# A change to a kernel

A Trainium2 kernel in raw Bass. Each change is traced through the code before it is run; then its result is given, and at the end why.

## The inputs

From the reference program:

~~~python
D_MODEL = 1024
BATCH = 1
SEQ = 256
DEPTH = 2
N_EVEN = (DEPTH + 1) // 2
N_ODD = DEPTH // 2
NORM_EPS = 1e-6
HEAD_DIM = 64
ROPE_DIM = HEAD_DIM // 4
ROPE_THETA = 500000.0
MASK_NEG = -1e30
RWKV_HEADS = 8
RWKV_WIDTH = RWKV_HEADS * HEAD_DIM
RWKV_DECAY_RANK = 32
RWKV_A_RANK = 32
RWKV_GATE_RANK = 96
RWKV_GN_EPS = 64e-5
RWKV_COLS = 3 * RWKV_WIDTH + RWKV_DECAY_RANK + RWKV_A_RANK + RWKV_GATE_RANK
RWKV_SPLITS = [RWKV_WIDTH, 2 * RWKV_WIDTH, 3 * RWKV_WIDTH, 3 * RWKV_WIDTH + RWKV_DECAY_RANK, 3 * RWKV_WIDTH + RWKV_DECAY_RANK + RWKV_A_RANK]
NSA_Q_HEADS = 8
NSA_KV_HEADS = 2
NSA_GROUP = NSA_Q_HEADS // NSA_KV_HEADS
NSA_WIDTH = NSA_Q_HEADS * HEAD_DIM
NSA_KV_WIDTH = NSA_KV_HEADS * HEAD_DIM
NSA_COLS = NSA_WIDTH + 6 * NSA_KV_WIDTH + 3 * NSA_Q_HEADS
NSA_SPLITS = [NSA_WIDTH + i * NSA_KV_WIDTH for i in range(7)]
CMP_BLOCK = 32
CMP_STRIDE = 16
CMP_HIDDEN = 2 * HEAD_DIM
SLC_BLOCK = 64
SLC_TOPN = 16
SLC_Q_CHUNK = 64
WINDOW = 512
WIN_BLOCK = 128
~~~

The reference program's inputs, by name, type and shape:

~~~text
x: float32 [1, 256, 1024]
norm_mix: float32 [2, 1024]
norm_ffn: float32 [2, 1024]
norm_final: float32 [1024]
hyb_w_in: float32 [1, 1024, 3000]
hyb_w_out: float32 [1, 1024, 1024]
rwkv_mu: float32 [1, 1696]
rwkv_w0: float32 [1, 512]
rwkv_w_up: float32 [1, 32, 512]
rwkv_a0: float32 [1, 512]
rwkv_a_up: float32 [1, 32, 512]
rwkv_g_up: float32 [1, 96, 512]
rwkv_k_k: float32 [1, 512]
rwkv_k_a: float32 [1, 512]
rwkv_r_k: float32 [1, 8, 64]
rwkv_gn_w: float32 [1, 512]
rwkv_gn_b: float32 [1, 512]
nsa_pe_k: float32 [1, 32, 64]
nsa_w1_k: float32 [1, 2048, 128]
nsa_b1_k: float32 [1, 128]
nsa_w2_k: float32 [1, 128, 64]
nsa_pe_v: float32 [1, 32, 64]
nsa_w1_v: float32 [1, 2048, 128]
nsa_b1_v: float32 [1, 128]
nsa_w2_v: float32 [1, 128, 64]
ssm_w_in: float32 [1, 1024, 5152]
ssm_conv_w: float32 [1, 4, 3072]
ssm_conv_b: float32 [1, 3072]
ssm_dt_bias: float32 [1, 32]
ssm_a_log: float32 [1, 32]
ssm_d: float32 [1, 32]
ssm_norm_w: float32 [1, 2048]
ssm_w_out: float32 [1, 2048, 1024]
moe_wg: float32 [2, 1024, 4]
moe_bg: float32 [2, 4]
moe_we: float32 [2, 1024, 32]
moe_be: float32 [2, 32]
moe_w_gate: float32 [2, 32, 1024, 512]
moe_w_up: float32 [2, 32, 1024, 512]
moe_w_down: float32 [2, 32, 512, 1024]
~~~

## The kernel

This version passes the check below. Parts that the changes do not touch are left out, as marked.

~~~python
import math
import numpy as np
import concourse.bass as bass
from concourse import mybir
from contextlib import ExitStack
F32 = mybir.dt.float32
F32R = mybir.dt.float32r
U32 = mybir.dt.uint32
I32 = mybir.dt.int32
ALU = mybir.AluOpType
ACT = mybir.ActivationFunctionType
AX = mybir.AxisListType
P = 128
D = 1024
SEQ = 256
HALVES = SEQ // P
KD = D // P
BANK = 512
NEG = -1e30
HEADS, HD = 8, 64
RW = HEADS * HD
W_RANK, A_RANK, G_RANK = 32, 32, 96
RWKV_COLS = 3 * RW + W_RANK + A_RANK + G_RANK
KV = 2
GQ = HEADS // KV
# ... lines 26 to 29 left out
NCMP, CBLK, CSTR = 15, 32, 16
# ... lines 31 to 33 left out
GROUPS = 4
# ... lines 35 to 39 left out
CAP, CAP_S = 64, 32
# ... lines 41 to 44 left out
FIXED = -(-NSLOT // CHUNKS)
BIG = 10
OVER = FIXED + 16
OVER_RING = 2
FIRST_KEY = 16384.0
def columns(spec):
    at, out = 0, {}
    for name, n in spec:
        out[name] = (at, n)
# ... lines 54 to 66 stand in the diff
                       ("ssm_d", DI // P), ("ssm_norm", DI // P),
                       ("rb0", 1), ("rb1", 1)])
ROWS, NROWS = columns([("mix0", D), ("ffn0", D), ("mix1", D), ("ffn1", D), ("final", D), ("gn_w", RW),
                       ("gn_b", RW), ("dt_bias", MH), ("a_log", MH)])
def shape_tables():
    c = np.zeros((P, NCONST), np.float32)
    def put(name, v):
        at, n = CONST[name]
        c[:, at:at + n] = v.reshape(P, n)
    i = np.arange(P)
    put("ident", np.eye(P))
    put("before", (i[:, None] < i[None, :]).astype(np.float32))
    put("upto", (i[:, None] <= i[None, :]).astype(np.float32))
    put("ones", np.ones((P, P)))
    head = np.arange(HEADS)
    put("headones", (i[:, None] // HD == np.arange(2)[None, :]).astype(np.float32))
    put("headsum", np.stack([head[None, :] == 2 * m + i[:, None] // HD for m in range(4)], 1).astype(np.float32))
    spread = np.zeros((P, 4, P), np.float32)
    for m in range(4):
        spread[:HEADS, m, :] = head[:, None] == 2 * m + i[None, :] // HD
    put("headspread", spread)
    loc, pos = i[:, None] % CHK, np.arange(CHK)
    put("ident64", (loc == pos[None, :]).astype(np.float32))
    put("strict_upto", np.concatenate([loc < pos[None, :], loc <= pos[None, :]], 1).astype(np.float32))
    put("slots", np.tile(np.arange(P) % CAP, (P, 1)))
    put("slots_s", np.tile(np.arange(P) % CAP_S, (P, 1)))
    e = np.arange(EXPERTS)
    put("key", np.tile(np.maximum(FIXED - e, 0) * FIRST_KEY - e, (P, 1)))
    put("scankeep", np.tile((np.arange(SEQ) % CHK != 0), (P, 1)))
    put("causal", np.concatenate([np.zeros((P, P)), np.where(i[None, :] <= i[:, None], 0, NEG)], 1))
    tok = i[:, None] + P * np.arange(HALVES)[None, :]
    end = np.arange(NCMP) * CSTR + CBLK - 1
    put("cmpok", (end[None, None, :] <= tok[:, :, None]).astype(np.float32))
    inv = np.power(np.float32(500000.0), -np.arange(ROPE_HALF, dtype=np.float32) * np.float32(2.0 / 16))
    ang = tok[:, :, None].astype(np.float32) * inv
    put("cos", np.cos(ang)), put("sin", np.sin(ang))
    cang = np.zeros((P, ROPE_HALF), np.float32)
    cang[:NCMP] = end[:, None].astype(np.float32) * inv
    put("ccos", np.cos(cang)), put("csin", np.sin(cang))
# ... lines 106 to 111 stand in the diff
    def __init__(self, key, new):
        self.key, self.n, self.new = key, 0, new
    def one(self, mark=None):
        self.n += 1
        if mark is not None:
            assert mark not in self.new, mark
            self.new[mark] = (self.key, self.n)
        return 1
def build(nc, a, known, new):
    ctx = ExitStack()
    sem = lambda name: ctx.enter_context(nc.semaphore(name))
    pe_done, act_done, dve_done, pool_done = sem("pe_done"), sem("act_done"), sem("dve_done"), sem("pool_done")
    sems = {"pe": pe_done, "act": act_done, "dve": dve_done, "pool": pool_done}
    E = {k: Count(k, new) for k in sems}
    PE, AC, DV, PO = E["pe"], E["act"], E["dve"], E["pool"]
    def at(*mark):
        who, n = known.get(mark, ("pe", 1))
        return sems[who], n
# ... lines 130 to 132 left out
    bank = [ctx.enter_context(nc.psum_tensor(f"bank{i}", [P, BANK], F32)) for i in range(4)]
# ... lines 134 to 137 left out
    def C(name, rows=P):
        o, n = CONST[name]
        return cst[0:rows, o:o + n] if o < SHARED else cst_hyb[0:rows, o - SHARED:o - SHARED + n]
    def FT(name, rows=P):
        o, n = FEAT[name]
        return feat[0:rows, o:o + n]
    def row_src(name):
        o, n = ROWS[name]
        return a["rows"][0:1, o:o + n].to_broadcast([P, n])
    turn = {"n": {}, "at": {}, "last": [None] * 8}
    def take(pe, *job, pool=tuple(range(8))):
        n = turn["n"].get(pool, 0)
        turn["n"][pool] = n + 1
        b = pool[n % len(pool)]
        if turn["last"][b] is not None:
            pe.wait_ge(*at("read", *turn["last"][b]))
        turn["last"][b] = job
        new[("bank",) + job] = ("pe", b)
        return bank[b]
    def bank_of(*job):
        return bank[known.get(("bank",) + job, ("pe", 0))[1]]
# ... lines 159 to 172 left out
    def norm_act(act, tag, junk, ss, std):
        from_sums = tag in ("mix1", "final")
        for t in (1, 0) if from_sums else (0, 1):
# ... lines 176 to 181 left out
            nc.scalar.activation(std[:, t:t + 1], ss[:, t:t + 1], ACT.Sqrt, scale=1.0 / D, bias=eps_n[:, 0:1]).then_inc(
                act_done, AC.one(("std", tag, t)))
    def norm_dve(dve, tag, std, rstd, hg, turns=True):
# ... lines 185 to 194 left out
        for t in range(HALVES):
# ... lines 196 to 200 left out
            if turns:
                nc.vector.tensor_scalar(diag[:, t, :], C("ident"), rstd[:, t:t + 1], None, ALU.mult).then_inc(
# ... lines 203 to 215 left out
    def turn_act(act, tag, dst, tiles):
        for t in range(HALVES):
            for q in range(tiles // 4):
                act.wait_ge(*at("turn", tag, t, q))
                nc.scalar.copy(dst[:, 4 * q:4 * q + 4, t * P:(t + 1) * P],
                               bank_of("turn", tag, t, q)[:, :].rearrange("p (k t) -> p k t", k=4)).then_inc(
                    act_done, AC.one(("read", "turn", tag, t, q)))
    s_ld = {n: sem("ld_" + n) for n in ("x", "small", "gain", "w0", "w1", "w2", "par", "nsaw", "wj", "out", "rw", "ident")}
# ... lines 224 to 248 left out
    ux = Area(AREA)("ux", [P, HALVES, KD, P])
# ... lines 250 to 253 left out
    hg_, uT_ = hg_("hg", [P, HALVES, D]), uT_("uT", [P, KD, SEQ])
# ... lines 255 to 272 left out
    wdt = Area(moe.at)("wdt", [P, KD, MH])
    sel = moe("sel", [P, HALVES, 2, CAP])
    gain = Area(moe.at + 4 * 2 * KD * CAP_S)("gain", [P, D])
    xg = moe("xg", [P, 2, KD, CAP])
    selw = moe("selw", [P, HALVES, 2, P])
    selT = moe("selT", [P, 2, SEQ])
    rw = Area(moe.at)("rw", [P, KD, LW])
# ... lines 280 to 303 left out
    def chunk_at(n):
        s, i = divmod(n, CHUNKS)
# ... lines 306 to 321 left out
    def main_piece(layer, s, c):
        n = unit_of(s, c)
        landed, count = LANDED[layer, n]
        return n % NSLOT, raw_main[landed], count
    hyb = Area(AREA)
    R4 = lambda name: hyb(name, [P, 4, SEQ])
    nsac = hyb("nsac", [P, HALVES, 4 * HD])
    zlo, lo3 = hyb("zlo", [P, 2, SEQ + 1]), hyb("lo3", [P, 2, SEQ])
# ... lines 330 to 336 stand in the diff
    par = hyb("par", [P, 4 * RW])
    hyb_fed = int((hyb.at - 2 * 4 * RW - AREA) // SLOT_BYTES)
    rn = hyb("rn", [HEADS, SEQ])
    rkw = hyb("rkw", [P, 4, 2])
    qT = hyb("qT", [P, 4, SEQ])
    kT = hyb("kT", [P, 2, KV, SEQ])
    cmpv = hyb("cmpv", [NCMP, KV, HD])
    kcT = hyb("kcT", [P, KV, NCMP])
    cpen = hyb("cpen", [P, HALVES, NCMP])
    pc = hyb("pc", [P, 2, HALVES, 4, NCMP])
# ... lines 347 to 365 left out
    gate = hyb("gate", [P, HALVES, RW])
    uT = hyb("uT", [P, KD, SEQ])
    qk = hyb("qk", [P, HALVES, 2 * HEADS, HD])
    bon = hyb("bon", [P, HALVES, HEADS])
    st8 = hyb("st8", [P, HALVES, HEADS])
    hyb_half = hyb.slots()
    mixr = hyb("mixr", [P, HALVES, RW])
# ... lines 373 to 378 stand in the diff
    w1 = front[:, :].rearrange("p (l m) -> p l m", m=P)
    ar = front[:, 0:2 * D].rearrange("p (c x s) -> p c x s", c=4, x=2)
    vt = front[:, 2 * D:3 * D].rearrange("p (t d) -> p t d", t=HALVES)
    kt = front[:, 3 * D:4 * D].rearrange("p (t d) -> p t d", t=HALVES)
    pre = flat(uT[:, 0:4, :], "k", "t").rearrange("p (t d) -> p t d", t=HALVES)
    SL = HALVES * HEADS
    ring_ = flat(wr[:, :, :, :], "g", "k", "n")
# ... lines 386 to 396 left out
    S = dd[:, :, :].rearrange("p j (c s) -> p j c s", c=4)
# ... lines 398 to 402 left out
    pcT = flat(mixr[0:NCMP, :, :], "t", "d").rearrange("p (n s) -> p n s", s=P)
# ... lines 404 to 414 left out
    UNITS = [(t, br, g) for t in range(HALVES) for br in range(2) for g in range(KV)]
# ... lines 416 to 419 left out
    at64 = lambda q: slice(CHK * q, CHK * q + CHK)
    head = lambda e, c: slice((2 * c + e) * HD, (2 * c + e + 1) * HD)
    chunk = lambda t, q: slice(t * P + CHK * q, t * P + CHK * (q + 1))
    tok = lambda t: slice(t * P, (t + 1) * P)
    with nc.Block(name="hyb", no_gpsimd_drain=True) as block:
        @block.sync
        def _(sp):
# ... lines 427 to 445 left out
            for x, n in enumerate("kv"):
                load(sp, "nsaw", w1[HD * x:HD * x + HD, :, :], a["nsa_w1_" + n][0].rearrange("(l d) m -> d l m", d=HD))
# ... lines 448 to 466 left out
        def _(dve):
# ... lines 468 to 473 left out
            def shifted(g, j):
# ... lines 475 to 478 left out
                for c in (c0, c0 + 1):
                    go(V.scalar_tensor_tensor(out=zz[:, c, :], in0=zz[:, c, :], scalar=FT("mu")[:, c:c + 1],
                                              in1=z[:, c, 1:SEQ + 1], op0=ALU.mult, op1=ALU.add), "zz", c)
            def shifted_lo(i, n, mu):
                dve.wait_ge(*at("read", "lo", i))
                did(V.tensor_tensor(lo3[0:n, i, :], zlo[0:n, i, 0:SEQ], zlo[0:n, i, 1:SEQ + 1], ALU.subtract))
                go(V.scalar_tensor_tensor(out=lo3[0:n, i, :], in0=lo3[0:n, i, :], scalar=FT(mu, n),
# ... lines 486 to 493 left out
            def scores(i):
# ... lines 495 to 498 left out
                mask = C("causal")[:, P:2 * P] if t == 0 else C("causal")
# ... lines 500 to 521 left out
            def compressed_turned(t):
                if t:
                    dve.wait_ge(*at("oc", 0))
                for e in range(2):
                    dve.wait_ge(*at("pcT", t, e))
                    go(V.tensor_copy(pcT[:, 4 * e:4 * e + 4, :],
                                     bank_of("pcT", t, e)[0:NCMP, :].rearrange("p (n s) -> p n s", n=4)),
                       "read", "pcT", t, e)
            def compressed_out(t):
                dve.wait_ge(*at("oc", t))
                did(V.tensor_tensor(otmp[:, :].rearrange("p (n i) -> p n i", i=HD),
                                    bank_of("oc", t)[:, :].rearrange("p (n i) -> p n i", i=HD),
                                    rep(gv[:, t, :, 0], HD, 2), ALU.mult), "read", "oc", t)
                did(V.tensor_tensor(mixn[:, t, :], mixn[:, t, :], otmp[:, :], ALU.add), "cmpout", t)
            nc.vector.memset(eps_n[:, 0:1], 1e-6)
            nc.vector.memset(eps_n[:, 1:2], GN_EPS)
# ... lines 538 to 543 stand in the diff
            norm_dve(dve, "mix0", std, rstd, u)
            dve.wait_ge(s_ld["small"], 48)
            ok = C("cmpok").rearrange("p (t n) -> p t n", t=HALVES)
            go(V.tensor_scalar(cpen[:, :, :], ok, 1.0, 1e30, ALU.subtract, ALU.mult))
            did(V.tensor_tensor(rkw[:, :, :], rep(C("headones"), 4), rep(FT("r_k"), 2, 2), ALU.mult), "rkw")
            dve.wait_ge(*at("read", "nsa", 1, 1))
            trig = [rep(C(n).rearrange("p (t d) -> p t d", t=HALVES), 2 * HEADS, 2) for n in ("cos", "sin")]
            rope(qk[:, :, :, :], *trig,
# ... lines 552 to 554 left out
            for g in range(KV):
                for half in range(2):
                    go(V.tensor_tensor(blk[:, 16 * half:16 * half + 16, g * NCMP:(g + 1) * NCMP],
                                       cT[:, g, 16 * half:16 * half + 16 * NCMP].rearrange("d (n b) -> d b n", b=16),
                                       rep(pe_[:, 16 * half:16 * half + 16], NCMP, 2), ALU.add), "blk", g, half)
# ... lines 560 to 562 left out
            for x in range(2):
                dve.wait_ge(*at("hsg", x))
                go(V.tensor_tensor(hid[:, x, :], hid[:, x, :], hsg[:, x, :], ALU.mult), "hid", x)
            shifted(NK, 1)
            dve.wait_ge(dve_done, DV.n)
            go(V.tensor_tensor(kk[:, :, :], k4, rep(FT("k_k"), SEQ, 2), ALU.mult))
            dve.wait_ge(*at("cmp"))
            go(V.tensor_copy(cmpk[:, :, :, :], rep(bank_of("cmp")[0:NCMP, 0:2 * HD].rearrange(
                "p (g d) -> p g d", g=KV), 2, 2)))
            did(V.tensor_copy(cmpv[:, :, :], bank_of("cmp")[0:NCMP, 2 * HD:4 * HD].rearrange("p (g d) -> p g d", g=KV)),
                "read", "cmp")
            ctrig = [rep(C(n, NCMP), 2 * KV) for n in ("ccos", "csin")]
            rope(cmpk[:, :, :, :].rearrange("p g x d -> p (g x) d"), *ctrig,
                 [crp[:, i, :].rearrange("p (n d) -> p n d", d=ROPE_HALF) for i in range(4)], "crope")
            for c in range(4):
                dve.wait_ge(*at("dcy", c))
                go(V.tensor_tensor_scan(cum[:, c, :], C("scankeep"), dcy[:, c, :], 0.0, ALU.mult, ALU.add))
# ... lines 580 to 584 left out
            go(V.tensor_copy(kcT[:, :, :], bank_of("kcT")[:, 0:KV * NCMP].rearrange("p (g n) -> p g n", g=KV)),
# ... lines 586 to 588 left out
            did(V.scalar_tensor_tensor(out=kp[:, :, :], in0=amt[:, :, :], scalar=-1.0, in1=rep(FT("k_a"), SEQ, 2),
# ... lines 590 to 596 left out
            for e in range(2):
                dve.wait_ge(*at("sc", e))
                for t in range(HALVES):
                    go(V.scalar_tensor_tensor(out=pc[:, e, t], in0=bank_of("sc", e)[
                        :, 4 * NCMP * t:4 * NCMP * (t + 1)].rearrange("p (m c) -> p m c", m=4), scalar=SCALE,
# ... lines 602 to 605 left out
            go(V.tensor_tensor(pcs, pcs, rep(cmx[:, :], NCMP, 2), ALU.subtract), "cexp_in")
# ... lines 607 to 621 left out
            go(V.tensor_copy(scl[:, :, :], dd[:, :, :].rearrange("p c (j s) -> p c j s", s=CHK)[:, :, :, CHK - 1]),
# ... lines 623 to 626 left out
            did(V.tensor_tensor(pcs, pcs, rep(cmx[:, :], NCMP, 2), ALU.mult))
# ... lines 628 to 633 left out
            lev0, levT = C("lev0"), C("levT").rearrange("p (l s) -> p l s", s=CHK)
            pair = C("strict_upto").rearrange("p (x s) -> p x s", x=2)
            for e in range(2):
                dve.wait_ge(*at("nn", e))
                go(V.tensor_tensor(split(tri)[:, :, e],
                                   bank_of("nn", e)[:, :].rearrange("p (t c s) -> p t c s", t=HALVES, c=4),
                                   rep(rep(lev0, 4), HALVES), ALU.mult), "read", "nn", e)
            dve.wait_ge(dve_done, DV.n)
            go(V.tensor_tensor(tri, tri, rep(C("ident64"), SL), ALU.add), "tri0")
# ... lines 643 to 651 left out
            go(V.tensor_tensor(lv[:, 1], nrb[:, :, 0, :], rep(levT[:, 1], SL), ALU.mult), "lvl", 1)
            did(V.tensor_tensor(triT, nrb[:, :, 0, :], rep(levT[:, 0], SL), ALU.mult))
            go(V.tensor_tensor(triT, triT, rep(C("ident64"), SL), ALU.add), "triT0")
# ... lines 655 to 661 left out
            def masked(l):
                if l > 1:
                    dve.wait_ge(*at("prod", l - 1, 1))
                go(V.tensor_tensor(lv[:, (l + 1) % 2], nrb[:, :, 0, :], rep(levT[:, l + 1], SL), ALU.mult),
                   "lvl", l + 1)
            def grown(l):
                for g in range(2):
                    for name, dst in (("dT", tri), ("dTT", triT)):
# ... lines 670 to 673 left out
                        go(V.tensor_tensor(sl, bank_of(name, l, g)[:, :].rearrange("p (c s) -> p c s", s=CHK), sl,
# ... lines 675 to 718 left out
            new[("read", "g", 0)] = new[("S", 1)]
            def maps(j):
                dve.wait_ge(*at("qm", j))
                both = bank_of("qm", j)[:, :].rearrange("p (c x s) -> p c x s", c=4, x=2)
                if j < NCHK - 1:
                    go(V.tensor_tensor(mt[:, j - 1], both[:, :, 1, :], rep(C("ident64"), 4), ALU.add), "mt", j)
                go(V.tensor_tensor(qt[:, j], both[:, :, 0, :], ar[:, :, 1, CHK * j:CHK * (j + 1)], ALU.add), "qt", j)
                new[("read", "qm", j)] = ("dve", DV.n)
# ... lines 727 to 731 left out
                did(V.tensor_tensor(S[:, j + 1], gs[:, j - 1], rep(scl[:, :, j], HD, 2), ALU.mult), "S", j + 1)
# ... lines 733 to 740 left out
            for t in range(HALVES):
                rows = slice(0, P) if t else slice(CHK, P)
                dve.wait_ge(*at("read", "y", t))
                for e in range(2):
                    dve.wait_ge(*at("qs", t, e))
                    go(V.tensor_tensor(byhead(mixr[rows, t, :])[:, e], byhead(mixr[rows, t, :])[:, e],
                                       bank_of("qs", t, e)[rows, 0:256].rearrange("p (c i) -> p c i", c=4),
# ... lines 748 to 766 left out
        def _(act):
# ... lines 768 to 771 left out
            A.copy(junk[:, 0:1], h[:, 0, 0:1]).then_inc(act_done, AC.one())
            new[("h", "mix0", 0)] = new[("h", "mix0", 1)] = ("act", AC.n)
            norm_act(act, "mix0", junk, ss, std)
            turn_act(act, "mix0", uT, KD)
            def columns_read(g, j):
                act.wait_ge(*at("feat", g, j))
                A.copy(z[:, 4 * g + 2 * j:4 * g + 2 * j + 2, 1:SEQ + 1],
                       bank_of("feat", g, j)[:, :].rearrange("p (c t) -> p c t", c=2)).then_inc(
                    act_done, AC.one(("read", "feat", g, j)))
            def exps(i):
                t, br, g = UNITS[i]
                act.wait_ge(*at("nmx", i))
                for n in range(GQ):
                    s = pr[:, i % 2, n, 0:P * (t + 1)]
                    o = 2 * (n % 2) + n // 2
                    A.activation(s, s, ACT.Exp, bias=nmx[:, i, n:n + 1], accum_out=den[:, i, o:o + 1]).then_inc(
                        act_done, AC.one())
                new[("exp", i)] = ("act", AC.n)
            def weights_read(i):
                for q in range(UNITS[i][0] + 1):
# ... lines 792 to 794 left out
                    A.copy(pT[:, i % 2, 4 * q:4 * q + 4, :], bank_of("ptT", i, q)[:, :].rearrange(
                        "p (n s) -> p n s", n=4)).then_inc(act_done, AC.one(("read", "ptT", i, q)))
            for t in range(HALVES):
                act.wait_ge(*at("nsa", 0, t))
                A.copy(qk[:, t, 0:HEADS, :], bank_of("nsa", 0, t)[:, :].rearrange("p (n d) -> p n d", d=HD)).then_inc(
                    act_done, AC.one(("read", "nsa", 0, t)))
            for t in range(HALVES):
                act.wait_ge(*at("nsa", 1, t))
                b = bank_of("nsa", 1, t)
                A.copy(qk[:, t, HEADS:2 * HEADS, :].rearrange("p (n x) d -> p n x d", x=2),
                       rep(b[:, 0:4 * HD].rearrange("p (n d) -> p n d", d=HD), 2, 2)).then_inc(act_done, AC.one())
                A.copy(nsac[:, t, :], b[:, 4 * HD:8 * HD]).then_inc(act_done, AC.one(("read", "nsa", 1, t)))
            for t in range(HALVES):
                act.wait_ge(*at("nsa", 2, t))
                A.copy(nsav[:, t, :], bank_of("nsa", 2, t)[:, 0:VG]).then_inc(act_done, AC.one(("read", "nsa", 2, t)))
            act.wait_ge(*at("cT"))
            A.copy(cT[:, :, :], bank_of("cT")[:, :].rearrange("p (g t) -> p g t", g=KV)).then_inc(
                act_done, AC.one(("read", "cT")))
            for i, (c0, n) in enumerate(LO):
                act.wait_ge(*at("lo", i))
                A.copy(zlo[0:n, i, 1:SEQ + 1], bank_of("lo", i)[0:n, 0:SEQ]).then_inc(
                    act_done, AC.one(("read", "lo", i)))
            for j in range(2):
                act.wait_ge(*at("qT", j))
                A.copy(qT[:, 2 * j:2 * j + 2, :], bank_of("qT", j)[:, :].rearrange("p (n t) -> p n t", n=2)).then_inc(
                    act_done, AC.one(("read", "qT", j)))
            for br in range(2):
                act.wait_ge(*at("kT", br))
                A.copy(kT[:, br, :, :], bank_of("kT", br)[:, :].rearrange("p (n t) -> p n t", n=2)).then_inc(
                    act_done, AC.one(("read", "kT", br)))
            act.wait_ge(*at("zlo", 0))
            A.activation(lo3[0:W_RANK, 0, :], lo3[0:W_RANK, 0, :], ACT.Tanh).then_inc(act_done, AC.one(("tanh",)))
            act.wait_ge(*at("zlo", 1))
            A.activation(lo3[0:G_RANK, 1, :], lo3[0:G_RANK, 1, :], ACT.Sigmoid).then_inc(act_done,
                                                                                      AC.one(("sgate",)))
# ... lines 830 to 842 stand in the diff
                i = A.activation(kk2[:, c, :], k4[:, c, :], ACT.Square, scale=FT("k_k")[:, c:c + 1])
            i.then_inc(act_done, AC.one(("kk2",)))
            for name, dst, bias in (("wup", dcy, "w0"), ("aup", amt, "a0")):
                for j in range(2):
                    act.wait_ge(*at(name, j))
                    for c in (2 * j, 2 * j + 1):
                        A.activation(dst[:, c, :], bank_of(name, j)[:, (c % 2) * SEQ:(c % 2 + 1) * SEQ], ACT.Sigmoid,
                                     bias=FT(bias)[:, c:c + 1]).then_inc(
                            act_done, AC.one(("dcy" if dst is dcy else "amt", c)))
                    new[("read", name, j)] = ("act", AC.n)
# ... lines 853 to 861 left out
            for t in range(HALVES):
                act.wait_ge(*at("gup", t))
                A.copy(gate[:, t, :], bank_of("gup", t)[:, :]).then_inc(act_done, AC.one(("read", "gup", t)))
# ... lines 865 to 872 left out
            def by_slot(name, dst, t):
                act.wait_ge(*at(name, t))
                A.copy(dst[:, slot(t, 0, 0):slot(t, 2, 0), :].rearrange("p (e c) s -> p e c s", e=2),
                       byslot(bank_of(name, t))).then_inc(act_done, AC.one(("read", name, t)))
            def by_token(name, dst, t):
                act.wait_ge(*at(name, t))
                A.copy(dst[:, t, :], bank_of(name, t)[:, :]).then_inc(act_done, AC.one(("read", name, t)))
            def products_read(l):
                for g in range(2):
# ... lines 882 to 884 left out
                    A.copy(prod[:, HEADS * g:HEADS * g + HEADS, :],
                           bank_of("prod", l, g)[:, :].rearrange("p (c s) -> p c s", s=CHK)).then_inc(
                        act_done, AC.one(("read", "prod", l, g)))
            act.wait_ge(*at("bon"))
            A.copy(bon[:, :, :], bank_of("bon")[:, 0:2 * HEADS].rearrange("p (t n) -> p t n", t=2)).then_inc(
# ... lines 890 to 908 left out
            for t in range(HALVES):
                act.wait_ge(*at("akv", t))
                A.copy(xr_[:, slot(t, 0, 0):slot(t, 2, 0), 1, :],
# ... lines 912 to 920 left out
            for t in range(HALVES):
                act.wait_ge(*at("wu", t, 0))
                A.copy(wu[:, slot(t, 0, 0):slot(t, 0, 4), :, :],
# ... lines 924 to 926 left out
            for j in range(1, NCHK - 1):
                act.wait_ge(*at("g", j))
                A.copy(gs[:, j - 1], bank_of("g", j)[:, 0:256].rearrange("p (c i) -> p c i", c=4)).then_inc(
# ... lines 930 to 933 left out
            for t in range(HALVES):
                act.wait_ge(*at("turnn", t))
                A.copy(srcn[:, :, tok(t)], bank_of("turnn", t)[:, :].rearrange("p (k t) -> p k t", k=4)).then_inc(
                    act_done, AC.one(("read", "turnn", t)))
            for t in range(HALVES):
                act.wait_ge(*at("gnsum", t))
                A.activation(st8[:, t, :], st8[:, t, :], ACT.Sqrt, scale=1.0 / HD, bias=eps_n[:, 1:2]).then_inc(
                    act_done, AC.one(("gnsqrt", t)))
            for t in range(HALVES):
                act.wait_ge(*at("turnr", t))
                A.copy(srcr[:, :, tok(t)], bank_of("turnr", t)[:, :].rearrange("p (k t) -> p k t", k=4)).then_inc(
                    act_done, AC.one(("read", "turnr", t)))
        @block.tensor
        def _(pe):
            T = nc.tensor
            left, right = (0, 1, 2, 3), (4, 5, 6, 7)
            ident = C("ident")
# ... lines 951 to 953 left out
            def by_tokens(g, n):
                w = weights(g)
                for t in range(HALVES):
                    b = take(pe, "nsa", g, t, pool=left)
                    for k in range(KD):
                        i = T.matmul(b[:, 0:n], uT[:, k, tok(t)], w[:, k, 0:n], start=(k == 0), stop=(k == KD - 1))
                    i.then_inc(pe_done, PE.one(("nsa", g, t)))
            def by_channels(g, kind, j):
                w = weights(g)
                b = take(pe, "feat", kind, j, pool=left)
                for c in range(2):
                    for k in range(KD):
                        i = T.matmul(b[:, c * SEQ:(c + 1) * SEQ], w[:, k, (2 * j + c) * P:(2 * j + c + 1) * P],
                                     uT[:, k, :], start=(k == 0), stop=(k == KD - 1))
                i.then_inc(pe_done, PE.one(("feat", kind, j)))
                if j:
                    new[("group", g)] = ("pe", PE.n)
# ... lines 971 to 975 left out
            turn_pe(pe, "mix0", u, KD)
# ... lines 977 to 980 left out
            new[("group", 0)] = ("pe", PE.n)
            by_tokens(1, 512)
            new[("group", 1)] = ("pe", PE.n)
            by_tokens(2, VG)
            pe.wait_ge(*at("read", "nsa", 1, 1))
            turned(("cT",), [nsac[:, t, tok(g)] for g in range(KV) for t in range(HALVES)], left)
            for x, (o, m) in enumerate(LO):
                b = take(pe, "lo", x, pool=left)
                for k in range(KD):
                    i = T.matmul(b[0:m, 0:SEQ], wr[:, 0, k, o:o + m], uT[:, k, :], start=(k == 0), stop=(k == KD - 1))
                i.then_inc(pe_done, PE.one(("lo", x)))
            new[("group", 2)] = ("pe", PE.n)
            pe.wait_ge(*at("rope"))
            two = lambda t, n: flat(qk[:, t, n:n + 2, :], "n", "d")
            for j in range(2):
                turned(("qT", j), [two(t, 4 * j + 2 * m) for m in range(2) for t in range(HALVES)], left)
            for br in range(2):
# ... lines 998 to 1016 stand in the diff
            pe.wait_ge(*at("tanh"))
            for x, name in enumerate(("wup", "aup")):
                lo = slice(W_RANK * x, W_RANK * (x + 1))
                for j in range(2):
                    b = take(pe, name, j, pool=right)
                    for c in (2 * j, 2 * j + 1):
                        i = T.matmul(b[:, (c % 2) * SEQ:(c % 2 + 1) * SEQ], par[lo, c * P:(c + 1) * P], lo3[lo, 0, :],
                                     start=True, stop=True)
                    i.then_inc(pe_done, PE.one((name, j)))
            pe.wait_ge(*at("hid", 1))
            b = take(pe, "cmp", pool=left)
            for x in range(2):
                for g in range(KV):
                    i = T.matmul(b[0:NCMP, (2 * x + g) * HD:(2 * x + g + 1) * HD],
                                 hid[:, x, g * NCMP:(g + 1) * NCMP], w2[:, x, :], start=True, stop=True)
# ... lines 1032 to 1034 left out
            for c in range(4):
                i = T.matmul(b[0:HEADS, 0:SEQ], C("headsum")[:, HEADS * c:HEADS * c + HEADS], kk2[:, c, :],
# ... lines 1037 to 1039 left out
            b = take(pe, "kcT", pool=left)
            for g in range(KV):
                i = T.transpose(b[:, g * NCMP:(g + 1) * NCMP], flat(cmpk[:, g, :, :], "x", "d"),
                                ident[0:NCMP, 0:NCMP])
            i.then_inc(pe_done, PE.one(("kcT",)))
            by_channels(4, NR, 0)
            def scores(i):
                t, br, g = UNITS[i]
                w = P * (t + 1)
                bs = [take(pe, "s", i, e, pool=left) for e in range(2)]
                for m in range(2):
                    for e in range(2):
                        o = T.matmul(bs[e][:, m * w:(m + 1) * w], qT[at64(e), 2 * g + m, tok(t)],
# ... lines 1053 to 1055 left out
            def weights_turned(i):
                pe.wait_ge(*at("exp", i))
                for q in range(UNITS[i][0] + 1):
                    turned(("ptT", i, q), [pr[:, i % 2, n, tok(q)] for n in range(GQ)], left)
            def attended(i):
                t, br, g = UNITS[i]
                pe.wait_ge(*at("read", "ptT", i, t))
                b = take(pe, "o", i, pool=left)
                v0 = br * KV * HD + g * HD
# ... lines 1065 to 1070 left out
            def compressed_turned(t):
                for e in range(2):
                    pe.wait_ge(*at("pc", e))
                    b = take(pe, "pcT", t, e, pool=left)
                    for m in range(4):
                        i = T.transpose(b[0:NCMP, m * P:(m + 1) * P], pc[:, e, t, m, :], ident)
                    i.then_inc(pe_done, PE.one(("pcT", t, e)))
            def compressed_out(t):
                pe.wait_ge(*at("read", "pcT", t, 1))
                b = take(pe, "oc", t, pool=left)
# ... lines 1081 to 1087 left out
            bs = [take(pe, "sc", e, pool=left) for e in range(2)]
            for t in range(HALVES):
                for m in range(4):
                    for e in range(2):
                        i = T.matmul(bs[e][:, (4 * t + m) * NCMP:(4 * t + m + 1) * NCMP], qT[at64(e), m, tok(t)],
# ... lines 1093 to 1102 left out
            for j in range(2):
                b = take(pe, "rnb", j, pool=right)
                for c in (2 * j, 2 * j + 1):
                    i = T.matmul(b[:, (c % 2) * SEQ:(c % 2 + 1) * SEQ], C("headspread", HEADS)[:, c * P:(c + 1) * P],
# ... lines 1107 to 1112 left out
            def against(name, left_):
                for t in range(HALVES):
                    bs = [take(pe, name, t, e, pool=right) for e in range(2)]
                    for c in range(4):
                        for e in range(2):
                            for q in range(2):
                                i = T.matmul(bs[e][at64(q), 2 * c * CHK:2 * (c + 1) * CHK].rearrange(
# ... lines 1120 to 1124 left out
            bs = [take(pe, "nn", e, pool=right) for e in range(2)]
            for t in range(HALVES):
                for c in range(4):
                    for e in range(2):
                        for q in range(2):
                            i = T.matmul(bs[e][at64(q), (t * 4 + c) * CHK:(t * 4 + c + 1) * CHK],
# ... lines 1131 to 1149 left out
            def squares(b, g, left_, right_):
                for s in range(HEADS):
                    for q in range(2):
                        i = T.matmul(b[at64(q), s * CHK:(s + 1) * CHK], left_[at64(q), HEADS * g + s, :],
# ... lines 1154 to 1221 left out
            for t in range(HALVES):
                pe.wait_ge(*at("read", "dTT", LAST, t))
                for e in range(2):
                    b = take(pe, "wu", t, e, pool=right)
                    for c in range(4):
                        for q in range(2):
                            i = T.matmul(b[at64(q), 2 * c * CHK:2 * (c + 1) * CHK], triT[at64(q), slot(t, e, c), :],
# ... lines 1229 to 1241 left out
            def queries(j):
                t, q = j // 2, j % 2
                b = take(pe, "qm", j, pool=right)
                for c in range(4):
                    for e in range(2):
                        i = T.matmul(b[at64(e), 2 * c * CHK:2 * (c + 1) * CHK], wu[at64(q), slot(t, e, c), 0, :],
# ... lines 1248 to 1260 left out
            def carried(j, bs, last):
                q = j % 2
                for c in range(4):
                    for e in range(2):
                        i = T.matmul(bs[e][at64(q), c * HD:(c + 1) * HD], qt[at64(e), j, c, :], S[at64(e), j, c, :],
# ... lines 1266 to 1268 left out
            def step(j):
# ... lines 1270 to 1291 left out
            step(1)
# ... lines 1293 to 1295 left out
            step(2)
            pe.wait_ge(*at("out", 7))
            for t in range(HALVES):
                turned(("turnn", t), [mixn[:, t, tok(c)] for c in range(4)], left)
# ... lines 1300 to 1305 left out
            js = [[take(pe, "join", "hyb", t, c, pool=left) for c in range(2)] for t in range(HALVES)]
# ... lines 1307 to 1340 left out
    def experts(layer, then):
        tag = f"ffn{layer}"
        new[("h", tag, 0)] = new[("h", tag, 1)] = ("dve", DV.n)
        ids = C("slots")[:, 0:EXPERTS]
# ... lines 1345 to 1349 left out
        def router_act(act):
# ... lines 1351 to 1353 left out
            turn_act(act, tag, uT_, KD)
            act.wait_ge(*at("logits", tag))
            S.activation(lgT[:, :], bank_of("logits", tag)[:, 0:SEQ], ACT.Identity, bias=FT(f"rb{layer}")).then_inc(
                act_done, AC.one(("read", "logits", tag)))
            act.wait_ge(*at("de", tag))
            for t in range(HALVES):
                S.activation(gex[:, t, :], bank_of("folded", tag)[:, t * LG:t * LG + EG], ACT.Exp, bias=ngm[:, t:t + 1],
# ... lines 1361 to 1363 left out
        def router_pe(pe):
            T = nc.tensor
            for t in range(HALVES):
                pe.wait_ge(*at("h", tag, t))
                for n in range(2):
                    i = T.matmul(bank[ACC[2 * t + n]][:, :], C("ident"), h[:, t, n * BANK:(n + 1) * BANK], start=True,
                                 stop=False)
            i.then_inc(pe_done, PE.one(("opened", tag)))
            turn_pe(pe, tag, hg_, KD, pool=FREE)
# ... lines 1373 to 1375 left out
            for k in range(KD):
                lo = LW * (k % 2)
                i = T.matmul(b[lo:lo + LW, 0:SEQ], rw[:, k, :], uT_[:, k, :], start=(k < 2), stop=(k >= KD - 2))
            i.then_inc(pe_done, PE.one(("logits", tag)))
            pe.wait_ge(*at("read", "logits", tag))
            b = take(pe, "folded", tag, pool=(TURN_BANK,))
            for t in range(HALVES):
                i = T.matmul(b[:, t * LG:(t + 1) * LG], lgT[:, t * P:(t + 1) * P], C("ident64")[:, 0:LG], start=True,
                             stop=True)
            i.then_inc(pe_done, PE.one(("folded", tag)))
            for j in range(3):
                T.matmul(bank[GU_BANK][:, :], C("ident"), cst[:, 0:BANK], start=True, stop=True)
            pe.wait_ge(*at("hit", tag))
            b = take(pe, "rank", tag, pool=(SIDE_BANK,))
            T.matmul(b[:, 0:HALVES * EXPERTS], C("before"), hit[:, :, :], start=True, stop=False)
            T.matmul(b[:, EXPERTS:2 * EXPERTS], C("ones"), hit[:, 0, :], start=False, stop=True).then_inc(
                pe_done, PE.one(("rank", tag)))
            b = take(pe, "count", tag, pool=(Y_BANK,))
            for t in range(HALVES):
                i = T.matmul(b[:, 0:EXPERTS], C("ones"), hit[:, t, :], start=(t == 0), stop=(t == HALVES - 1))
            i.then_inc(pe_done, PE.one(("count", tag)))
        def router_dve(dve):
# ... lines 1398 to 1405 left out
            for t in range(HALVES):
                go(V.tensor_scalar(ux[:, t], hg_[:, t, :].rearrange("p (q k) -> p k q", k=KD), rstd_[:, t:t + 1], None,
                                   ALU.mult), "uhi", tag, t)
            dve.wait_ge(*at("folded", tag))
            lg = bank_of("folded", tag)[:, 0:HALVES * LG].rearrange("p (t c) -> p t c", t=HALVES)
# ... lines 1411 to 1453 left out
        def counts_dve(dve):
# ... lines 1455 to 1460 left out
            did(V.scalar_tensor_tensor(out=key[:, 0, :], in0=counted, scalar=float(EXPERTS), in1=C("key"), op0=ALU.mult,
# ... lines 1462 to 1504 left out
        def act_pass(act, ps, b0, p0, plan, opens=False):
# ... lines 1506 to 1525 left out
            def run(t):
                small, next_small, first, last = pair_of(plan, t)
                n, to = (CAP_S, sg_s) if small else (CAP, sg[:, :, :])
                for odd in range(2):
                    e = t * 2 + odd
                    act.wait_ge(S["used"], USES * (b0 + e) + 2)
                    nc.scalar.copy(gus[:, :, :], bank[GU_BANK][:, :].rearrange("p (q j) -> p j q", j=4)).then_inc(
# ... lines 1533 to 1899 left out
    with nc.Block(name="ssm", no_gpsimd_drain=True) as block:
# ... lines 1901 to 2023 left out
                go(V.tensor_copy(h[:, t, :], sums[:, t, :]), "read", "sums", t)
# ... lines 2025 to 2107 left out
        def _(act):
# ... lines 2109 to 2116 left out
            def conv_silu(h):
                G, j = XJ[h]
                for c in (4 * G + 2 * j, 4 * G + 2 * j + 1):
                    act.wait_ge(*at("conv", c))
                    A.activation(xc(c), xc(c), ACT.Silu, bias=FT("conv_b")[:, c:c + 1]).then_inc(
                        act_done, AC.one(("xc", c)))
            def tokens_read(g):
                for t in range(HALVES):
# ... lines 2125 to 2127 left out
                    A.copy(xt[:, g % 2, t, :], bank_of("xt", g, t)[:, :]).then_inc(
# ... lines 2129 to 2142 left out
            def root(g):
# ... lines 2144 to 2146 left out
                A.activation(rs[:, :], bank_of("sum", g)[:, 0:SEQ], ACT.Sqrt, scale=1.0 / BANK,
                             bias=eps_n[:, 2:3]).then_inc(act_done, AC.one(("ysqrt", g)))
# ... lines 2149 to 2156 left out
            A.activation(dtv[:, :, :], dtv[:, :, :], ACT.Ln, bias=1.0).then_inc(act_done, AC.one(("ln1p",)))
# ... lines 2158 to 2219 left out
        def _(pe):
# ... lines 2221 to 2255 left out
            def total(g):
                parts = 1 if g < GROUPS - 1 else 4
                pe.wait_ge(*at("added" if parts == 1 else "square", g))
# ... lines 2259 to 2286 left out
            T.matmul(b[:, MH:2 * MH], C("upto"), ad[:, 1, :], start=False, stop=True).then_inc(
# ... lines 2288 to 2380 left out
def kernel(**inputs):
# ... lines 2382 to 2386 left out
    rows = _np.zeros((1, NROWS), _np.float32)
# ... lines 2388 to 2411 left out
    part = lambda at, n: _np.arange(RWKV_COLS + at, RWKV_COLS + at + n)
# ... lines 2413 to 2422 left out
        at, _ = FEAT[f"rb{i}"]
# ... lines 2424 to 2426 left out
    for last in (False, True):
# ... lines 2428 to 2431 left out
        new = {}
# ... lines 2433 to 2436 left out
~~~

## The check

Each version is built for the chip and then run in the instruction-level simulator with its race detector on. The run must end, and the outputs must be finite and agree with the reference within bounds. A version can fail by a data race, a semaphore race, a deadlock, NaN or inf, wrong values, a read of memory that it has not written, or a refusal by the build. The simulator fills memory that was never written with NaN and refuses most reads of bytes that still belong to an earlier tile.

## Change 1, to the kernel above

~~~diff
--- before.py
+++ after.py
@@ -54,13 +54,14 @@
         at += n
     return out, at
 CHK = 64
+BLK = 32
 NCHK = SEQ // CHK
 LEVELS = range(1, 6)
 CONST, NCONST = columns([("ident", 128), ("before", 128), ("upto", 128), ("ones", 128),
                          ("ident64", CHK), ("slots", 128), ("slots_s", 128), ("key", 32),
                          ("headones", 2), ("headsum", 32), ("headspread", 512), ("scankeep", 256), ("strict_upto", 2 * CHK),
                          ("causal", 256), ("cmpok", 30), ("cos", 16), ("sin", 16), ("ccos", 8), ("csin", 8),
-                         ("lev0", CHK), ("levT", 6 * CHK)])
+                         ("lev0", CHK), ("levT", 6 * CHK), ("fold", BLK)])
 SHARED = CONST["headones"][0]
 FEAT, NFEAT = columns([("mu", 12), ("mu_wa", 1), ("mu_g", 1), ("w0", 4), ("a0", 4), ("k_k", 4),
                        ("k_a", 4), ("r_k", 4), ("b1_k", 1), ("b1_v", 1), ("conv_w", 4 * NXT), ("conv_b", NXT),
@@ -106,6 +107,7 @@
     lev = np.stack([(loc >> (l + 1) == pos[None, :] >> (l + 1)) & (loc >> l & 1 == 1)
                     & (pos[None, :] >> l & 1 == 0) for l in range(6)], 1).astype(np.float32)
     put("lev0", lev[:, 0])
+    put("fold", (i[:, None] % BLK == np.arange(BLK)[None, :]).astype(np.float32))
     put("levT", np.tile(lev[:CHK].transpose(2, 1, 0), (2, 1, 1)))
     return c
 class Count:
@@ -330,7 +332,7 @@
     cT = hyb("cT", [P, KV, SEQ])
     w2 = hyb("w2", [P, 2, HD])
     pe_ = hyb("pe_", [P, CBLK])
-    blk = hyb("blk", [P, CBLK, KV * NCMP])
+    blk = hyb("blk", [P, CBLK, BLK])
     hid, hsg = hyb("hid", [P, 2, KV * NCMP]), hyb("hsg", [P, 2, KV * NCMP])
     cmpk = hyb("cmpk", [NCMP, KV, 2, HD])
     crp = hyb("crp", [NCMP, 4, 2 * KV * ROPE_HALF])
@@ -373,6 +375,7 @@
     amt, dcy = R4("amt"), R4("dcy")
     wr = hyb("wr", [P, 2, KD, BANK])
     cst_hyb = hyb("cst_hyb", [P, NCONST - SHARED])
+    hid4 = hyb("hid4", [P, 2, P])
     flat = lambda ap, *dims: ap.rearrange("p " + " ".join(dims) + " -> p (" + " ".join(dims) + ")")
     u = front[:, 0:2 * D].rearrange("p (t d) -> p t d", t=HALVES)
     junk = front[:, 3 * D:4 * D]
@@ -538,6 +541,7 @@
             nc.vector.memset(eps_n[:, 2:3], 1e-5)
             nc.vector.memset(eps_n[:, 3:4], 0.0)
             nc.vector.memset(z[:, :, 0:1], 0.0)
+            nc.vector.memset(blk[:, :, KV * NCMP:BLK], 0.0)
             nc.vector.memset(zlo[:, :, 0:1], 0.0).then_inc(dve_done, DV.one(("consts",)))
             dve.wait_ge(s_ld["ident"], 16)
             dve.wait_ge(s_ld["x"], 16)
@@ -830,13 +834,17 @@
             A.activation(gts[:, :, :], nsav[:, :, 4 * HD:4 * HD + 24], ACT.Sigmoid).then_inc(act_done,
                                                                                           AC.one(("gates",)))
             columns_read(NK, 0)
+            act.wait_ge(*at("hid", "parts"))
+            for x in range(2):
+                A.copy(hid4[:, x, :], bank_of("hid", "part", x)[:, 0:P]).then_inc(
+                    act_done, AC.one(("read", "hid", "part", x)))
             for x, n in enumerate("kv"):
                 act.wait_ge(*at("hid", "mm", x))
-                A.activation(hsg[:, x, :], bank_of("hid", "mm", x)[:, 0:KV * NCMP], ACT.Sigmoid,
-                             bias=FT("b1_" + n)).then_inc(act_done, AC.one())
-                A.activation(hid[:, x, :], bank_of("hid", "mm", x)[:, 0:KV * NCMP], ACT.Identity,
-                             bias=FT("b1_" + n)).then_inc(act_done, AC.one(("hsg", x)))
-                new[("read", "hid", "mm", x)] = ("act", AC.n)
+                folded = bank_of("hid", "mm")[:, BLK * x:BLK * x + KV * NCMP]
+                A.activation(hsg[:, x, :], folded, ACT.Sigmoid, bias=FT("b1_" + n)).then_inc(act_done, AC.one())
+                A.activation(hid[:, x, :], folded, ACT.Identity, bias=FT("b1_" + n)).then_inc(
+                    act_done, AC.one(("hsg", x)))
+            new[("read", "hid", "mm")] = ("act", AC.n)
             columns_read(NK, 1)
             act.wait_ge(*at("zz", 7))
             for c in range(4):
@@ -998,19 +1006,25 @@
                 turned(("kT", br), [two(t, HEADS + 4 * br + 2 * g) for g in range(KV) for t in range(HALVES)], left)
             by_channels(3, NK, 0)
             pe.wait_ge(*at("blk", 1, 1))
-            bs = [take(pe, "hid", "mm", x, pool=left) for x in range(2)]
+            bs = [take(pe, "hid", "part", x, pool=left) for x in range(2)]
+            for l in range(CBLK):
+                q = slice(BLK * (l % 4), BLK * (l % 4) + BLK)
+                for x in range(2):
+                    rows = slice(HD * x, HD * x + HD)
+                    i = T.matmul(bs[x][q, 0:P], blk[rows, l, :], w1[rows, l, :], start=(l < 4), stop=(l >= CBLK - 4))
+            i.then_inc(pe_done, PE.one(("hid", "parts")))
             w = weights(3)
             b = take(pe, "feat", NK, 1, pool=left)
-            for l in range(CBLK):
-                for x in range(2):
-                    i = T.matmul(bs[x][:, 0:KV * NCMP], w1[HD * x:HD * x + HD, l, :], blk[HD * x:HD * x + HD, l, :],
-                                 start=(l == 0), stop=(l == CBLK - 1))
-                    if l == CBLK - 1:
-                        i.then_inc(pe_done, PE.one(("hid", "mm", x)))
-                if l % 2:
-                    c, step = divmod(l // 2, KD)
-                    i = T.matmul(b[:, c * SEQ:(c + 1) * SEQ], w[:, step, (2 + c) * P:(3 + c) * P], uT[:, step, :],
-                                 start=(step == 0), stop=(step == KD - 1))
+            for c in range(2):
+                for k in range(KD):
+                    i = T.matmul(b[:, c * SEQ:(c + 1) * SEQ], w[:, k, (2 + c) * P:(3 + c) * P], uT[:, k, :],
+                                 start=(k == 0), stop=(k == KD - 1))
+                if c == 0:
+                    pe.wait_ge(*at("read", "hid", "part", 1))
+                    f = take(pe, "hid", "mm", pool=left)
+                    for x in range(2):
+                        T.matmul(f[:, BLK * x:BLK * x + BLK], hid4[:, x, :], C("fold"), start=True,
+                                 stop=True).then_inc(pe_done, PE.one(("hid", "mm", x)))
             i.then_inc(pe_done, PE.one(("feat", NK, 1)))
             new[("group", 3)] = ("pe", PE.n)
             pe.wait_ge(*got("par"))
~~~

### Trace

Step 1. The hunks, in order.
- Constants: `BLK = 32`; CONST gains `("fold", BLK)` at its end, so NCONST and `cst_hyb` grow by 32 floats (128 B) per partition.
- `put("fold", ...)` stores 1 where i % 32 == j.
- `blk` goes from [P, 32, 30] to [P, 32, 32], 256 B more per partition.
- New `hid4` [P, 2, 128], 1024 B per partition, is placed after `cst_hyb`.
- DVE: a memset of `blk[:, :, 30:32]`.
- ACT: a wait on ("hid","parts"), two copies into `hid4`, then the sigmoid and identity reads from one shared bank.
- PE: partial products by quadrant into two banks, the feature group unmixed from them, and two folding matmuls into one new bank.

Step 2. Constants. "fold" comes last, so its offset is at least SHARED and `C("fold")` is a slice of `cst_hyb` of shape [128, 32]. `put` reshapes a (128, 32) array, which fits. The load lines are left out. The tensor's width follows NCONST, and DVE waits for `s_ld["small"]` at 48 before producing "rope" and "blk", both of which PE waits for. The printed lines leave no missing wait here.

Step 3. Space. Growth is 128 + 256 + 1024 = 1408 B per partition. The other sizes are left out, so no total can be formed. The growth of `blk` also moves `hyb.at`, from which `hyb_fed` is computed; the users of `hyb_fed` are left out.

Step 4. Is every element of `blk` written before PE reads it? DVE writes columns 0:30 through `go(V.tensor_tensor(blk[:, 16 * half:..., g * NCMP:(g + 1) * NCMP]`: g=0 gives 0:15 and g=1 gives 15:30. The memset fills 30:32 for all 32 l. PE waits for ("blk", 1, 1), a later DVE increment, and DVE is strict FIFO. The columns are disjoint, so the memset and the adds do not conflict. All 32 columns are defined.

Step 5. Partial products by hand. At l=0, q=0:32, x=0: `blk[0:64, 0, :]` is [64, 32] stationary and `w1[0:64, 0, :]` is [64, 128] moving, so the output is [32, 128] in `bs[0][0:32, 0:128]`. For x=1, rows 64:128 go to `bs[1]`. At l=3, q=96:128, start is still true. At l=17, q=32:64, start and stop are false. At l=31, q=96:128, stop is true.
Does a start at l=1 clear the sum of l=0? The Trainium skill's PSUM page states that a first matmul clears the bank only over the quadrants it writes, so quadrant 1 leaves quadrant 0 alone. Eight l values reach each quadrant, and the first has start. The row tiles 0:64 and 64:128 write different banks, so they do not meet in one bank. Output starts 0/32/64/96 are legal column tiles.

Step 6. ("hid","parts") is attached to the last matmul, l=31, x=1. Matmuls complete in program order, so `bs[0]` is complete as well. ACT waits for it and copies both banks. All 128 partitions and columns 0:128 are written. ("read","hid","part",x) is recorded for both jobs that `take` will look up.

Step 7. Pool rotation of `left`. In order from kT 0: kT0=b, kT1=b+1, feat(NK,0)=b+2, part0=b+3, part1=b, feat(NK,1)=b+1, mm=b+2, modulo 4. `take` for mm waits for ("read","feat",NK,0), which ACT marks in `columns_read(NK, 0)`, before its wait on "parts". Feat(NK,1) waits for the read of kT1, earlier on ACT. A later user of mm's bank looks up ("read","hid","mm"), which `new[("read", "hid", "mm")] = ("act", AC.n)` supplies after both x.

Step 8. Could it deadlock? PE issues the partials, then c=0 of the features, then waits for ("read","hid","part",1). ACT needs only "parts" for that, already issued on PE. ACT then waits for ("hid","mm",x), which follows on PE without the second feature half. `columns_read(NK, 1)` comes after both. There is no cycle.

Step 9. Arithmetic of the fold. `hid4[:, x, :]` is [128, 128] stationary with partition 32q+j; `fold` is [128, 32]. The output [m, j] is the sum over q of the partials at 32q+j, the old hidden value. x=0 lands in columns 0:32 and x=1 in 32:64. ACT reads 0:30 and 32:62. The second matmul's start clears bits only, and the first group is already finished, so its data stays. The values are right.

Step 10. Who touches the fold bank, and when? PE issues back to back:
`T.matmul(f[:, BLK * x:BLK * x + BLK], hid4[:, x, :], C("fold"), start=True, stop=True).then_inc(pe_done, PE.one(("hid", "mm", x)))`.
Let the x=0 increment be count n, so x=1 is n+1. ACT does, for x=0, `act.wait_ge(*at("hid", "mm", x))`, that is pe_done >= n, then reads `folded = bank_of("hid", "mm")[:, 0:30]` on all 128 partitions. At count n the x=1 matmul has not been shown complete; it writes columns 32:64 of the same bank on all four quadrants. Is it held back? PE has no wait between x=0 and x=1, and ACT has none for n+1 before its two x=0 reads. The removed code used two banks, one per x, so its early release of x=0 was safe; the move into one bank kept the early release.
The byte ranges are disjoint: bytes 0:120 against 128:256. The PSUM page says that a TensorE write and a ScalarE read in one bank and quadrant at once collide even at disjoint columns, and that guards must go by bank and quadrant. This closes nothing in favour of the change: the pair is unordered in one bank.

Step 11. The neighbouring places. For x=1 ACT waits for n+1, after which PE continues with c=1 of the features in bank b+1, not in the fold bank. The partial banks are read only after "parts", and PE writes to neither before their reads are awaited. `hid4` is written once for each x, and PE waits for the second copy. DVE still waits for ("hsg", x), which is still marked.

Step 12. Weighing. Shapes, values, waits and rotation all hold up. The one fault is the fold bank: the ACT reads for x=0 against the PE write for x=1, which no semaphore orders. It is a bank conflict, expected to be reported when both are in flight or simply unordered. The remaining doubt is whether the detector counts disjoint columns of one bank, plus the unseen space layout. The forecast is a data race in PSUM.

Verdict before the run: it fails with a data race (chance of passing: 21 in 100).

### Result

The version failed with a data race.

~~~text
PsumBankConflict: PSUM bank conflict (core 0): Activation READ(bank1) and the earlier PE WRITE(bank1) both use PSUM bank 5, partitions 0-31, and nothing orders them: the earlier instruction is PE instruction #190 and engine Activation is only synchronized with PE instructions through #189.
Prior Instruction I-1156 :  PE Matmult out=[dt.float32@bank1_set+32:[[512, 128], [1, 32]]] in=[dt.float32@cst_hyb_147_set+1712:[[1744, 128], [1, 32]], dt.float32@hid4_148_set+128:[[256, 128], [1, 128]]] start_tensor_calc=True stop_tensor_calc=True tile_size=(128, 128) tile_position=(0, 0)  update:S[pe_done]++1
Current Instruction I-739 : ACT Activation wait:S[pe_done]>=20 out=[dt.float32@hsg_105_set:[[60, 128], [1, 30]]] in=[dt.float32@bank1_set:[[512, 128], [1, 30]], dt.float32@feat_set+34:[[190, 128], [1, 1]], 1, 0] func=ActivationFunctionType.Sigmoid  update:S[act_done]++1
~~~

## Trying a fix

Step 10 found this fault. PE #190 is its x=1 fold, writing `bank1_set+32`; ACT's x=0 Sigmoid reads that bank, PSUM bank 5, after `pe_done` 20, which covers only #189. Both reads must follow ("hid", "mm", 1); one hoisted wait keeps the shared bank.

~~~diff
--- before.py
+++ after.py
@@ -839,6 +839,6 @@
                 A.copy(hid4[:, x, :], bank_of("hid", "part", x)[:, 0:P]).then_inc(
                     act_done, AC.one(("read", "hid", "part", x)))
+            act.wait_ge(*at("hid", "mm", 1))
             for x, n in enumerate("kv"):
-                act.wait_ge(*at("hid", "mm", x))
                 folded = bank_of("hid", "mm")[:, BLK * x:BLK * x + KV * NCMP]
                 A.activation(hsg[:, x, :], folded, ACT.Sigmoid, bias=FT("b1_" + n)).then_inc(act_done, AC.one())
~~~

All four ACT reads now follow the second fold's increment, which also covers the first. PE issues both folds before its second feature half, so the later wait adds no cycle, and no count changes. The later features use another bank. What remains is a second fault hidden behind the first: the bank rotation after the extra `take`, or the moved areas and `hyb_fed`, whose users are left out. A pass is likely. Chance of passing: 82 in 100.

The patched version passed the check.

The run confirms the cause and the whole patched version in the simulator; it was not run on a chip. The hoisted wait cures the fault, because both folds have ended before ACT's first read. It gives up only the x = 0 reads beside the x = 1 fold, which was the conflict itself. The increment of x = 0 stays, though ACT no longer waits for it by itself. The feared faults in rotation and areas did not show.

## Why change 1 failed

The rule is the Trainium skill's, on its PSUM page: a TensorE write and a ScalarE read are kept apart by bank and quadrant, whatever their columns. Before the change each x had its own bank, which made the early release of x = 0 safe.

By that page a chip is exposed as well: when the accesses overlap it raises `PSUM_COLLISION` and the reader can get wrong data. Whether these two short accesses overlap on a chip was not run.

The trace in hindsight. The forecast was right, and step 10 decided it: it holds, with the unordered pair and the bank and quadrant rule over disjoint bytes 0:120 and 128:256. The result settles the doubt in step 12: the detector does count disjoint columns of one bank. Step 3's open question of space closes too, since the patched version was built and passed. Steps 2 and 3 rested on left-out load lines and sizes. The patched version keeps the quadrant partials, the `blk` memset, `hid4` and the rotation that steps 4 to 9 accepted.

To carry over. When results that had a PSUM bank each are packed into one bank, check that any two accesses by different engines to the same bank and quadrant are ordered one way or the other, whatever their columns. A wait for the matmul that wrote the reader's own columns does not order a later matmul into that bank and quadrant.
